# Transformer block with convolution, differential attention and a routed 32-expert MLP

A Trainium2 kernel in raw Bass, and a series of changes to it. Each change is traced through the code, then its result is given.

The kernel runs one block over 256 tokens of width 1024: adaptive norm, a gated 31-tap convolution, eight-head differential attention, then a top-4 router over 32 experts. `sp` streams weight blocks and expert chunks into the slots of `W`, `pe` multiplies into eight PSUM banks, `act_e` and `dve` evacuate and transform the results, and `pool` builds constants and splits biases into bfloat16 parts. Before the experts, banks 0 to 3 rotate by use number, with `bank_full` and `bank_free` counts ordering filling and emptying. Tokens are grouped into units of 32 slots per expert, 32 to 63 units in all, and `act_e` and `dve` each run a `Fori` over them beside `pe`'s `unit` sequence. Within a unit, `UP`, `GX`, `DOWN` and `TR` are fixed banks, and counters such as `xt_done`, `xs_ready`, `t_done` and `cmb_ready` order the engines.

## The inputs

The reference program's inputs, by name, type and shape:

~~~text
x: float32 [1, 256, 1024]
c: float32 [1, 1024]
positions: int32 [1, 256]
w_ada: float32 [1, 1024, 6144]
b_ada: float32 [1, 6144]
norm1_g: float32 [1, 1024]
w_in: float32 [1, 1024, 7168]
conv_w: float32 [1, 31, 1024]
conv_b: float32 [1, 1024]
conv_ln_g: float32 [1, 1024]
conv_ln_b: float32 [1, 1024]
w_conv_out: float32 [1, 1024, 1024]
b_conv_out: float32 [1, 1024]
q_norm_g: float32 [1, 64]
k_norm_g: float32 [1, 64]
lambda_q1: float32 [1, 64]
lambda_k1: float32 [1, 64]
lambda_q2: float32 [1, 64]
lambda_k2: float32 [1, 64]
subln_g: float32 [1, 128]
w_attn_out: float32 [1, 1024, 1024]
b_gate: float32 [1, 2048]
w_o: float32 [1, 1024, 1024]
norm2_g: float32 [1, 1024]
w_router: float32 [1, 1024, 32]
b_router: float32 [1, 32]
w_up: float32 [1, 32, 1024, 2048]
b_up: float32 [1, 32, 2048]
w_down: float32 [1, 32, 1024, 1024]
b_down: float32 [1, 32, 1024]
~~~

## The kernel

This version passes the check below. Parts that the changes do not touch are left out, as marked.

~~~python
import math
from contextlib import ExitStack
import concourse.bass as bass
from concourse import mybir
F32 = mybir.dt.float32
BF16 = mybir.dt.bfloat16
I32 = mybir.dt.int32
U32 = mybir.dt.uint32
ALU = mybir.AluOpType
ACT = mybir.ActivationFunctionType
AX = mybir.AxisListType.X
P = 128
T = 256
TT = T // P
D = 1024
KD = D // P
NB = 512
HEADS = 8
HD = 64
VD = 128
ROT = 16
HALF = ROT // 2
THETA = 500000.0
TAPS = 31
PAD = TAPS - 1
EXPERTS = 32
TOPK = 4
SLOTS = 32
UCOLS = 64
GROUPS = P // SLOTS
CHUNKS = 6
EPS = 1e-6
PARTS = 5
MEAN_AT, VAR_AT = 2, 4
ALPHA = 1.702
LIMIT = 7.0
LAM_INIT = 0.2
SUBLN = 1.0 - LAM_INIT
BLOCKF = KD * NB
RING = 6
NSLOT = 11
GATE_SLOT, VALUE_SLOT, HEAD_SLOT, CONV_SLOT, SMALL_SLOT = 6, 7, 8, 9, 10
SLOT_ORDER = (0, VALUE_SLOT, 1, HEAD_SLOT, 2, 3, CONV_SLOT, GATE_SLOT, 4, 5, SMALL_SLOT)
MASKED = -1e30
ROUTED = 4096.0
TWO_PI = 6.283185307179586
TWO_PI_HI = 6.28125
TWO_PI_MID = 0.0019350051879882812
TWO_PI_LO = 3.0199159819567e-07
ROUND = 12582912.0
PI_F = 3.1415925
def build(nc, x, c, positions, w_ada, b_ada, norm1_g, w_in, conv_w, conv_b, conv_ln_g, conv_ln_b,
# ... lines 53 to 55 left out
    with ctx:
        def sb(name, shape, dt=F32):
            return ctx.enter_context(nc.sbuf_tensor(name, shape, dt))
        def sem(name):
            return ctx.enter_context(nc.semaphore(name))
        W = sb("weights", [P, NSLOT * BLOCKF])
        def slot(i, a=0, b=BLOCKF):
            return W[:, BLOCKF * i + a:BLOCKF * i + b]
# ... lines 64 to 76 left out
        def small(shape, dt=F32):
            nonlocal carved
            size = math.prod(shape[1:])
            width = (size + 1) // 2 if dt == BF16 else size
            flat = W[0:shape[0], BLOCKF * SMALL_SLOT + carved:BLOCKF * SMALL_SLOT + carved + width]
            carved += width
            assert carved <= BLOCKF
            flat = flat if dt == F32 else flat.bitcast(dt)
            if len(shape) == 2:
                return flat
            names = "abc"[:len(shape) - 1]
            return flat.rearrange(f"p ({' '.join(names)}) -> p {' '.join(names)}", **dict(zip(names, shape[1:])))
# ... lines 89 to 143 left out
        qk_junk = small([P, T])
        bias_f = v_tok[0:96, 0, 0:NB]
        bias_b = small([96, NB], BF16)
        bsel = small([96, 6, P], BF16)
        ln_std = small([P, T])
        identb = small([P, P], BF16)
        maskb = small([P, 3 * P], BF16)
        ones = small([P, P])
        ones_b = small([P, P], BF16)
        down_b = small([EXPERTS, P], BF16)
        ex = small([P, TT, EXPERTS])
        top_neg = small([P, TT])
        wr = small([P, KD, EXPERTS])
        wr_sum = small([P, EXPERTS])
        b2 = small([P, EXPERTS])
        esum = small([P, EXPERTS])
        mod2 = small([P, 2, KD])
        thr = small([EXPERTS, T // SLOTS])
        above = small([EXPERTS, T // SLOTS])
        pos0 = small([P, TT])
        h_ss = small([P, 2, TT])
# ... lines 165 to 178 left out
        rstd = small([P, 16])
        qk_ss = small([P, 2, 8])
        aT = small([P, 384])
        smax = small([P, 2, 4])
        ssum = small([P, 2, 4])
        srec = small([P, 4])
        br_b = small([P, EXPERTS])
        top = small([P, TT, 8])
        topi = small([P, TT, 8], U32)
        topn = small([P, TT * TOPK])
        tw = small([P, TT * TOPK])
        tsum = small([P, TT])
        comb = small([P, TT, EXPERTS])
        routed = small([P, TT, EXPERTS], BF16)
        iota_e = small([P, UCOLS])
        iota_s = small([P, GROUPS, SLOTS])
        tri = small([EXPERTS, 2, 3, EXPERTS], BF16)
        m_col = small([EXPERTS, 2], BF16)
        ecol = small([3 * EXPERTS, 10])
        PS = [ctx.enter_context(nc.psum_tensor(f"bank{i}", [P, NB], F32)) for i in range(8)]
        UP, GX, DOWN, TR = PS[0], PS[1], PS[2], PS[3]
        Y = [[PS[4], PS[5]], [PS[6], PS[7]]]
# ... lines 201 to 231 left out
        UP_DONE, DOWN_DONE = chunk_used[3], chunk_used[5]
        out_left, out_right, stored, u_step = sem("out_left"), sem("out_right"), sem("stored"), sem("u_step")
        def block_of(w, col):
            return w[0, :, col:col + NB].rearrange("(k p) n -> p k n", p=P)
        def ada_block(col, i):
            return w_ada[0, :, col:col + 4 * NB].rearrange("(p k) n -> p k n", k=KD)[:, 2 * i:2 * i + 2, :]
# ... lines 238 to 257 left out
        SHIFT = (RING - len(blocks)) % RING
        def place(n):
            return (n + SHIFT) % RING
        def blk(n, k=KD):
            return W[:, place(n) * BLOCKF:(place(n) + 1) * BLOCKF].rearrange("p (k n) -> p k n", k=k)
        def parts_of(n):
            return 2 if CONV0 <= n < CONV0 + 4 else 1
        loads_before = [sum(parts_of(m) for m in range(n + 1) if place(m) == place(n)) for n in range(len(blocks))]
        used = {}
        def used_by(n, use):
            used[n] = (bank_full[use % 4], use // 4 + 1)
        def chunk_slot(e, j):
            return (CHUNKS * e + j) % NSLOT
        def chunk_landed(e, j):
            return 16 * ((CHUNKS * e + j) // NSLOT + 1)
        def wslot(e, j):
            return slot(SLOT_ORDER[chunk_slot(e, j)])
        def up_chunk(e, g):
            return wslot(e, g).rearrange("p (r n) -> p r n", r=2)
        def down_chunk(e, h):
            return wslot(e, 4 + h).rearrange("p (g r n) -> p g r n", g=2, r=2)
# ... lines 279 to 296 left out
        CONV_USE = use_of["conv", 0]
        QK_USE = use_of["qk", 0]
        V_USE = use_of["v", 0]
        QKT_USE = use_of["qkT", 0]
        ADA_USE = [use_of["ada", 0], use_of["ada", 1]]
        YC_USE = [use_of["y_conv", i] for i in range(4)]
        OT_USE = use_of["oT", 0]
        YA_USE = use_of["y_attn", 0]
        MT_USE = use_of["mixT", 0]
        WO_USE = use_of["w_o", 0]
        M2T_USE = [use_of["mod2T", i] for i in range(2)]
        X1T_USE = [use_of["x1T", i] for i in range(4)]
        LGT_USE, LG_USE, RK_USE, GA_USE, END_USE, CT_USE, UN_USE = (
            use_of[n, 0] for n in ("lgT", "logits", "rank", "gather", "ends", "combT", "units"))
        assert GA_USE % 4 == 1
        MEAN_USE, VAR_USE = use_of["mean", 0], use_of["var", 0]
        def gate_use(h):
            return use_of["gate", h]
        def aT_use(h):
            return use_of["aT", h]
        def o_use(h):
            return use_of["o", h]
# ... lines 319 to 333 left out
        def bank(use):
            return PS[use % 4]
        def full(eng, use):
            eng.wait_ge(bank_full[use % 4], use // 4 + 1)
        def freed(eng, use):
            eng.wait_ge(bank_free[use % 4], use // 4 + 1)
        def fill(pe, use):
            if use >= 4:
                pe.wait_ge(bank_free[use % 4], use // 4)
        block = ctx.enter_context(nc.Block())
        @block.sync
        def _(sp):
            sp.dma_start(cT[:], c.rearrange("b (p k) -> p (b k)", k=KD)).then_inc(in_c, 16)
            for n, src in enumerate(blocks):
                if n == 1:
                    sp.dma_start(x_tok[:], x[0].rearrange("(t p) d -> p t d", p=P)).then_inc(in_x, 16)
                if n == 2:
                    sp.wait_ge(zeroed, 1)
                    sp.dma_start(ada_bias[0:P:32, 0, :], b_ada[0, 0:4 * NB].rearrange("(g n) -> g n", g=4)).then_inc(in_rows, 16)
                if n >= RING:
                    sp.wait_ge(*used[n - RING])
                dst = blk(n, src.shape[1])
                for half in range(parts_of(n)):
                    pair = parts_of(n) == 2
                    sp.dma_start(dst[:, :, T * half:T * half + T] if pair else dst,
                                 src[:, :, half, :] if pair else src).then_inc(blk_full[place(n)], 16)
            def load_chunk(e, j):
                if j < 4:
                    src = w_up[0, e, 2 * P * j:2 * P * j + 2 * P, :].rearrange("(p r) n -> p (r n)", r=2)
                    dst = wslot(e, j)
                else:
                    src = w_down[0, e, NB * (j - 4):NB * (j - 4) + NB, :].rearrange("(g p r) n -> p g (r n)", g=2, r=2)
                    dst = wslot(e, j).rearrange("p (g n) -> p g n", g=2)
                sp.dma_start(dst, src).then_inc(w_full[chunk_slot(e, j)], 16)
            sp.wait_ge(*used[COUT0])
            load_chunk(0, 0)
            full(sp, OT_USE + 3)
            load_chunk(0, 1)
            sp.wait_ge(*used[COUT0 + 1])
            load_chunk(0, 2)
            sp.wait_ge(ebias_ready, 3 * PARTS)
            load_chunk(0, 3)
            for i in range(2):
                sp.wait_ge(*used[AOUT0 + i])
                load_chunk(0, 4 + i)
            full(sp, YA_USE + 3)
            load_chunk(1, 0)
            full(sp, MT_USE + 3)
            load_chunk(1, 1)
            for i in range(2):
                sp.wait_ge(*used[WO0 + i])
                load_chunk(1, 2 + i)
            sp.wait_ge(units_ready, 2)
            load_chunk(1, 4)
            for e in range(EXPERTS - 1):
                end = sp.value_load(unit_ends[0:1, e:e + 1], min_val=e + 1, max_val=UCOLS - 1)
                for j in range(CHUNKS):
                    n = CHUNKS * e + j + NSLOT
                    if n < CHUNKS * EXPERTS:
                        sp.wait_ge(chunk_used[j], end)
                        load_chunk(n // CHUNKS, n % CHUNKS)
            for tt in range(TT):
                for i, part_ready in enumerate((out_left, out_right)):
                    cs = slice(NB * i, NB * i + NB)
                    sp.wait_ge(part_ready, tt + 1)
                    sp.dma_start(out[0, tt * P:(tt + 1) * P, cs], x_tok[:, tt, cs]).then_inc(stored, 16)
            sp.wait_ge(stored, 16 * 2 * TT)
        @block.gpsimd
        def _(pool):
            g = nc.gpsimd
            n = 0
            def step(ins):
                nonlocal n
                n += 1
                ins.then_inc(made, 1)
                pool.wait_ge(made, n)
            step(g.memset(ones[:], 1.0))
            step(g.affine_select(out=ident[:], in_=ones[:], pattern=[[-1, P]], base=0, channel_multiplier=1,
# ... lines 412 to 415 left out
                step(g.affine_select(out=maskb[:, o:o + P], in_=maskb[:, o:o + P], pattern=[[-1, P]], base=0,
                                     channel_multiplier=1, compare_op=ALU.is_ge, fill=MASKED))
            step(g.memset(upper[:], 1.0))
            for tt in range(TT):
                step(g.affine_select(out=upper[:, tt, :], in_=upper[:, tt, :], pattern=[[1, T]], base=-P * tt,
                                     channel_multiplier=-1, compare_op=ALU.is_ge, fill=0.0))
                step(g.affine_select(out=upper[:, tt, :], in_=upper[:, tt, :], pattern=[[1, T]], base=-P * tt,
                                     channel_multiplier=-1, compare_op=ALU.not_equal, fill=ROUTED))
            step(g.memset(ones_b[:], 1.0))
            step(g.memset(down_b[:], -float(SLOTS)))
            step(g.tensor_tensor(esum[:], ident[:, 0:EXPERTS], ident[:, EXPERTS:2 * EXPERTS], ALU.add))
            for i in (2, 3):
                step(g.tensor_tensor(esum[:], esum[:], ident[:, EXPERTS * i:EXPERTS * i + EXPERTS], ALU.add))
            step(g.iota(thr[:], pattern=[[SLOTS, T // SLOTS]], base=0, channel_multiplier=0,
                        allow_small_or_imprecise_dtypes=True))
            step(g.memset(thr[:, 0:1], -1.0))
            step(g.memset(tri[:], 1.0))
            for i, op in enumerate((ALU.is_ge, ALU.is_gt)):
                step(g.affine_select(out=tri[:, i, :, :], in_=tri[:, i, :, :], pattern=[[0, 3], [1, EXPERTS]], base=0,
# ... lines 435 to 446 left out
            step(g.memset(u_conv[:, :, 0:PAD], 0.0))
            pool.wait_ge(in_rowsb, 16 * 6)
            m = 0
            def part(ins, sem_, n):
                ins.then_inc(sem_, 1)
                pool.wait_ge(sem_, n)
            def parts(dst, src, rest, sem_, n):
                part(g.tensor_copy(dst[0:96, :], src[0:96, :]), sem_, n + 1)
                part(g.tensor_tensor(rest[0:96, :], src[0:96, :], dst[0:96, :], ALU.subtract), sem_, n + 2)
                for q in (1, 2):
                    rows = slice(32 * q, 32 * q + 32)
                    part(g.tensor_copy(dst[rows, :], rest[rows, :]), sem_, n + 2 + q)
                part(g.tensor_tensor(dst[64:96, :], rest[64:96, :], dst[64:96, :], ALU.subtract), sem_, n + PARTS)
            parts(bias_b, bias_f, bias_f, bias_step, 0)
            for gi in range(2):
                pool.wait_ge(bank_free[ADA_USE[gi] % 4], ADA_USE[gi] // 4 + 1)
            pool.wait_ge(sc_full, HEADS)
            for piece in range(3):
                src = b_up[0, :, D * piece:D * piece + D] if piece < 2 else b_down[0]
                dst = ebias[:, D * piece:D * piece + D]
                for q in range(3):
                    pool.dma_start(ebias_f[32 * q:32 * q + 32, :], src).then_inc(in_eb, 16)
                if piece == 0:
                    pool.wait_ge(swish_ready, KD)
                    for i in range(2):
                        for q in range(4):
                            pool.dma_start(gate1[32 * q:32 * q + 32, NB * i:NB * i + NB],
                                           modrow2[32 * i:32 * i + 32, 0, :]).then_inc(mod_ready, 16)
                        for q in range(2):
                            pool.dma_start(gate2[64 * i + 32 * q:64 * i + 32 * q + 32, :],
                                           modrow2[64 + 32 * i:96 + 32 * i, 1, :]).then_inc(mod_ready, 16)
                    pool.wait_ge(mod_ready, 16 * 12)
                pool.wait_ge(in_eb, 48 * (piece + 1))
                parts(dst, ebias_f, ebias_r, ebias_ready, PARTS * piece)
            pool.wait_ge(bank_full[LGT_USE % 4], LGT_USE // 4 + 1)
            g.memset(Cmb, 0.0).then_inc(cmb_ready, 1)
            g.memset(oe, 0.0).then_inc(oe_ready, 1)
        MADE = 1 + 1 + 1 + 1 + 2 + 1 + 2 * TT + 2 + 3 + 2 + (1 + 2) + (1 + 3) + 1 + 1 + HALF + 1
        @block.scalar
        def _(act_e):
            s = nc.scalar
            def load(dst, src, into):
                act_e.dma_start(dst, src).then_inc(into, 16)
            act_e.wait_ge(in_c, 16)
            s.activation(c_sig[:], cT[:], ACT.Sigmoid).then_inc(act_step, 1)
            act_e.wait_ge(zeroed, 1)
            taps_by_tile = conv_w[0].rearrange("w (k p) -> (w k) p", p=P)
# ... lines 494 to 501 left out
            for tt in range(TT):
                s.activation(buf_k[:, tt, :], x_tok[:, tt, :], ACT.Square, accum_out=ssq[:, tt:tt + 1]).then_inc(x_ssq, 1)
            act_e.wait_ge(x_ssq, TT)
            act_e.wait_ge(zeroed, 1)
            s.activation(rstd[:, 0:TT], ssq[:, 0:TT], ACT.Sqrt, scale=1.0 / D, bias=eps[:]).then_inc(x_ssq, 1)
            act_e.wait_ge(xT_done, 2)
            act_e.wait_ge(bank_free[MT1_USE % 4], MT1_USE // 4 + 1)
            for k in range(4):
                s.activation(h1T[:, k, :], PS[4 + k // 2][:, T * (k % 2):T * (k % 2) + T], ACT.Identity,
                             scale=mod1[:, 1, k:k + 1], bias=mod1[:, 0, k:k + 1]).then_inc(h1T_low, 1)
            for i, w in enumerate((lambda_q1, lambda_k1, lambda_q2, lambda_k2)):
                load(lam_in[:, i, :], w.to_broadcast([P, HD]), in_small)
# ... lines 514 to 517 left out
            def glu_gate(k):
                full(act_e, CONV_USE + k)
                if k >= 2:
                    freed(act_e, CONV_USE + k - 2)
                s.activation(sg_conv[:, k % 2, :], bank(CONV_USE + k)[:, T:2 * T], ACT.Sigmoid).then_inc(glu_sig, 1)
# ... lines 523 to 536 left out
            act_e.wait_ge(lam_arg, 1)
            s.activation(lam[:, 2:4], lam[:, 0:2], ACT.Exp).then_inc(lam_arg, 1)
            for k in range(3, KD):
                glu_gate(k)
# ... lines 541 to 557 left out
            def keep_aT(h):
                use = aT_use(h)
                full(act_e, use)
                s.copy(aT[:], bank(use)[:, 0:384]).then_inc(bank_free[use % 4], 1)
# ... lines 562 to 567 left out
            for h in range(HEADS):
                par = h % 2
                act_e.wait_ge(s_max, h + 1)
                for part in range(2):
                    sc = PS[4 + 2 * par + part]
                    for blk_q, (a, b) in enumerate(((0, P), (P, 3 * P))):
                        at = 2 * blk_q + part
                        s.activation(pr[:, par, part, a:b], sc[:, a:b], ACT.Exp, scale=HD ** -0.5,
                                     bias=smax[:, par, at:at + 1], accum_out=ssum[:, par, at:at + 1]).then_inc(exp_done, 1)
                if h:
                    keep_aT(h - 1)
                use = gate_use(h)
                full(act_e, use)
                s.copy(gates[:, h % 2, NB * (h // 2):NB * (h // 2) + NB], bank(use)[:, :]).then_inc(bank_free[use % 4], 1)
                if h:
                    attended(h - 1)
# ... lines 584 to 586 left out
                if h == VAR_AT:
                    full(act_e, VAR_USE)
                    s.activation(ln_std[:], bank(VAR_USE)[:, 0:T], ACT.Sqrt, scale=1.0 / D, bias=eps[:]).then_inc(
                        bank_free[VAR_USE % 4], 1)
                if h == VAR_AT + 1:
                    act_e.wait_ge(ln_ready, 1)
                    for k in range(KD):
                        s.activation(u_conv[:, k, 0:T], conv_acc[:, k, :], ACT.Sigmoid, scale=cols[:, 8 + k:9 + k],
                                     bias=cols[:, 16 + k:17 + k]).then_inc(sw_sig, 1)
            keep_aT(HEADS - 1)
            attended(HEADS - 1)
            act_e.wait_ge(o_ready, 2 * HEADS)
            s.activation(rstd[:], ssq[:], ACT.Sqrt, scale=1.0 / VD, bias=eps[:]).then_inc(o_ready, 1)
            for tt in range(TT):
                s.activation(gates[:, tt, :], gates[:, tt, :], ACT.Sigmoid).then_inc(gate_ready, 1)
# ... lines 602 to 610 left out
            def square(tt, half):
# ... lines 612 to 614 left out
                s.activation(junk, x_tok[:, tt, NB * half:NB * half + NB], ACT.Square,
                             accum_out=h_ss[:, half, tt:tt + 1]).then_inc(h_sq, 1)
            def keep_x1T(i):
                tt, half = i // 2, i % 2
                full(act_e, X1T_USE[i])
                s.copy(x1T[:, 4 * half:4 * half + 4, P * tt:P * tt + P],
                       bank(X1T_USE[i])[:, :].rearrange("p (k t) -> p k t", k=4)).then_inc(bank_free[X1T_USE[i] % 4], 1)
# ... lines 622 to 625 left out
            square(1, 1)
            act_e.wait_ge(h_rms, 1)
            act_e.wait_ge(h_sq, 4)
            for tt in range(TT):
                s.activation(rstd2[:, tt:tt + 1], h_ss[:, 1, tt:tt + 1], ACT.Sqrt, scale=1.0 / D,
                             bias=h_bias[:, tt:tt + 1]).then_inc(h_rms, 1)
            full(act_e, LGT_USE)
            s.copy(lgT_sb, bank(LGT_USE)[:, 0:T]).then_inc(bank_free[LGT_USE % 4], 1)
            act_e.wait_ge(lg_ready, 1)
            for tt in range(TT):
                s.activation(tw[:, TOPK * tt:TOPK * tt + TOPK], top[:, tt, 0:TOPK], ACT.Exp, bias=top_neg[:, tt:tt + 1],
                             accum_out=tsum[:, tt:tt + 1]).then_inc(tw_ready, 1)
                s.activation(ex[:, tt, :], lg[:, tt, :], ACT.Exp, bias=top_neg[:, tt:tt + 1]).then_inc(tw_ready, 1)
            act_e.wait_ge(gathered, 1)
            s.copy(xg, GX[:, 0:T]).then_inc(xs_ready, 1)
            full(act_e, CT_USE)
            s.copy(combT, bank(CT_USE)[0:EXPERTS, 0:T]).then_inc(bank_free[CT_USE % 4], 1)
            act_e.wait_ge(units_ready, 2)
            count = act_e.value_load(unit_ends[0:1, EXPERTS - 1:EXPERTS], min_val=EXPERTS, max_val=UCOLS - 1)
            with act_e.Fori(0, count) as u:
                act_e.wait_ge(glu_ready, u + 1)
                s.activation(sg, glu, ACT.Sigmoid, scale=ALPHA).then_inc(sg_ready, 1)
                act_e.wait_ge(gathered, u + 2)
                s.copy(xg, GX[:, 0:T]).then_inc(xs_ready, 1)
                act_e.wait_ge(t_done, u + 1)
                s.copy(actT, TR[:, 0:T].rearrange("p (r s) -> p r s", r=2)).then_inc(actT_ready, 1)
                s.copy(Cmb, TR[:, T:2 * T]).then_inc(cmb_ready, 1)
            for tt in range(TT):
                act_e.wait_ge(combined, 2 * tt + 2)
                s.copy(x_tok[:, tt, NB:D], Y[tt][1][:, :]).then_inc(out_right, 1)
        @block.vector
        def _(dve):
            v = nc.vector
            n = 0
            def step(ins):
                nonlocal n
                n += 1
                ins.then_inc(dve_step, 1)
                dve.wait_ge(dve_step, n)
# ... lines 665 to 669 left out
            v.tensor_tensor(c_act[:], c_sig[:].unsqueeze(2).to_broadcast([P, KD, 32]),
                            cT[:].unsqueeze(2).to_broadcast([P, KD, 32]), ALU.mult).then_inc(c_ready, 1)
            dve.wait_ge(x_ssq, TT + 1)
            step(v.reciprocal(rstd[:, 0:TT], rstd[:, 0:TT]))
            for tt in range(TT):
                v.tensor_scalar(h1[:, tt, :], x_tok[:, tt, :], rstd[:, tt:tt + 1], None, ALU.mult).then_inc(xn_ready, 1)
            full(dve, CWT_USE)
            v.tensor_copy(convw[:], bank(CWT_USE)[:, 0:KD * TAPS]).then_inc(
                bank_free[CWT_USE % 4], 1)
            full(dve, CLT_USE)
            step(v.tensor_copy(cols[:], bank(CLT_USE)[:, 0:48]))
            v.tensor_scalar(cols[:, 25:26], cols[:, 24:25], SUBLN, None, ALU.mult).then_inc(bank_free[CLT_USE % 4], 1)
            dve.wait_ge(in_rows, 16)
            full(dve, M1_USE)
# ... lines 684 to 696 left out
            def ada_row(gi):
                use = ADA_USE[gi]
                dve.wait_ge(in_rows2, 64)
                full(dve, use)
                v.tensor_tensor(modrow2[:, gi, :], bank(use)[:, :], ada_bias[:, 1 + gi, :], ALU.add).then_inc(bank_free[use % 4], 1)
            def glu_tile(k):
                use = CONV_USE + k
                dve.wait_ge(glu_sig, k + 1)
                v.tensor_tensor(u_conv[:, k, PAD:PAD + T], bank(use)[:, 0:T], sg_conv[:, k % 2, :],
                                ALU.mult).then_inc(bank_free[use % 4], 1)
            def tap(k, w):
                at = KD * w + k
                return convw[:, at:at + 1]
# ... lines 710 to 801 left out
            def columns(gi, first):
                return bank(M2T_USE[gi])[:, :].rearrange("p (h r q z) -> p q h r z", h=2, r=2, q=4)[:, first:first + 2, :, :, 0]
# ... lines 804 to 817 left out
            def swish(k):
                dve.wait_ge(sw_sig, k + 1)
                step(v.tensor_scalar(conv_acc[:, k, :], conv_acc[:, k, :], cols[:, 8 + k:9 + k], cols[:, 16 + k:17 + k],
                                     ALU.mult, ALU.add))
                v.tensor_tensor(conv_acc[:, k, :], conv_acc[:, k, :], u_conv[:, k, 0:T], ALU.mult).then_inc(swish_ready, 1)
# ... lines 823 to 879 left out
            v.tensor_tensor(wr_sum[0:1, :], wr_sum[0:1, :], br_b[0:1, :], ALU.add).then_inc(ws_ready, 1)
            v.tensor_tensor(wr[:], wr[:], mod2[:, 1, :].unsqueeze(2).to_broadcast([P, KD, EXPERTS]), ALU.mult).then_inc(ws_ready, 1)
            dve.wait_ge(gate_ready, TT)
            for i in range(4):
# ... lines 884 to 925 left out
            for tt in range(TT):
                ins = v.max_index(topi[:, tt, :], top[:, tt, :], lg[:, tt, :])
            step(ins)
            step(v.tensor_copy(topn[:].rearrange("p (t k) -> p t k", t=TT), topi[:, :, 0:TOPK]))
            places = (P, TT * TOPK, EXPERTS)
            step(v.tensor_tensor(comb4, iota_e[:, 0:EXPERTS].unsqueeze(1).to_broadcast(places),
                                 topn[:].unsqueeze(2).to_broadcast(places), ALU.is_equal))
            v.tensor_reduce(routed[:], comb4.rearrange("p (t k) e -> p t e k", t=TT), axis=AX,
                            op=ALU.max).then_inc(routed_ready, 1)
            v.tensor_scalar(top_neg[:], top[:, :, 0], -1.0, None, ALU.mult).then_inc(lg_ready, 1)
            full(dve, RK_USE)
            v.tensor_scalar(pos0[:], bank(RK_USE)[:, T + 4:T + 4 + TT], -ROUTED, None, ALU.add).then_inc(pos0_ready, 1)
            step(v.tensor_copy(ecol[0:EXPERTS, 0:1], bank(RK_USE)[0:EXPERTS, T:T + 1]))
            dve.wait_ge(pos0_ready, 1)
            for tt in range(TT):
                ins = v.tensor_scalar(pick[:, tt, :], place_s[:, 0, :], pos0[:, tt:tt + 1], rstd2[:, tt:tt + 1],
                                      ALU.is_equal, ALU.mult)
            ins.then_inc(pick_ready, 1)
            e = slice(0, EXPERTS)
            step(v.tensor_scalar(above[:], thr[:], ecol[e, 0:1], None, ALU.is_lt))
            step(v.tensor_reduce(ecol[e, 1:2], above[:], axis=AX, op=ALU.add))
            v.tensor_copy(m_col[:, 0:1], ecol[e, 1:2]).then_inc(m_ready, 1)
            v.tensor_scalar(rankT, bank(RK_USE)[0:EXPERTS, 0:T], -ROUTED, None, ALU.add).then_inc(bank_free[RK_USE % 4], 1)
            dve.wait_ge(tw_ready, 2 * TT)
            step(v.reciprocal(tsum[:], tsum[:]))
            for tt in range(TT):
                ins = v.scalar_tensor_tensor(comb[:, tt, :], ex[:, tt, :], tsum[:, tt:tt + 1], routed[:, tt, :], ALU.mult, ALU.mult)
            ins.then_inc(comb_ready, 1)
            full(dve, END_USE)
            step(v.tensor_copy(unit_ends[:], bank(END_USE)[0:1, 32:32 + EXPERTS]))
            v.tensor_copy(ecol[:, 3:5], bank(END_USE)[0:3 * EXPERTS, 0:2]).then_inc(bank_free[END_USE % 4], 1)
            freed(dve, END_USE)
            step(v.tensor_scalar(u_end, iota_e[0:3 * EXPERTS, :], ecol[:, 3:4], None, ALU.is_ge))
            step(v.scalar_tensor_tensor(onehot, iota_e[0:3 * EXPERTS, :], ecol[:, 4:5], u_end, ALU.is_ge, ALU.subtract))
            v.tensor_copy(onehot_b, onehot).then_inc(oh_ready, 1)
            v.scalar_tensor_tensor(ubase, iota_e[e, :], ecol[e, 4:5], onehot[e, :], ALU.subtract, ALU.mult).then_inc(oh_ready, 1)
            v.tensor_copy(sel, onehot[:, 0:1].to_broadcast([3 * EXPERTS, SLOTS])).then_inc(sel_ready, 1)
            def apply_mod(link, at, done):
                seen = GX[:, T:2 * T].rearrange("p (r g s) -> p r g s", r=2, g=GROUPS)
                to = xgT.rearrange("p r (g s) -> p r g s", g=GROUPS)
                link(v.tensor_tensor(to, seen, xg_scale.unsqueeze(3).to_broadcast([P, 2, GROUPS, SLOTS]), ALU.mult), at)
                v.tensor_tensor(to, to, xg_shift.unsqueeze(3).to_broadcast([P, 2, GROUPS, SLOTS]), ALU.add).then_inc(done, 1)
            dve.wait_ge(xt_done, 1)
            apply_mod(lambda ins, at: step(ins), 0, xm_ready)
            full(dve, UN_USE)
            b = bank(UN_USE)
            v.tensor_copy(upos, b[:, 0:TT * UCOLS].rearrange("p (t u) -> p t u", t=TT)).then_inc(units_ready, 1)
            v.tensor_copy(uwt, b[:, 128:128 + TT * UCOLS].rearrange("p (t u) -> p t u", t=TT)).then_inc(units_ready, 1)
            dve.wait_ge(units_ready, 2)
            def make_pick(u):
                for tt in range(TT):
                    ins = v.tensor_scalar(pick[:, tt, :], place_s[:, 0, :], upos[:, tt, bass.ds(u, 1)], rstd2[:, tt:tt + 1],
                                          ALU.is_equal, ALU.mult)
                ins.then_inc(pick_ready, 1)
            def make_sel(u):
                v.tensor_copy(sel, onehot[:, bass.ds(u, 1)].to_broadcast([3 * EXPERTS, SLOTS])).then_inc(sel_ready, 1)
            count = dve.value_load(unit_ends[0:1, EXPERTS - 1:EXPERTS], min_val=EXPERTS, max_val=UCOLS - 1)
            PER_UNIT = 3
            with dve.Fori(0, count) as u:
                def link(ins, k):
                    ins.then_inc(u_step, 1)
                    dve.wait_ge(u_step, u * PER_UNIT + k)
                dve.wait_ge(xt_done, u + 1)
                for tt in range(TT):
                    ins = v.tensor_scalar(pickw[:, tt, :], place_s.rearrange("p a s -> p (a s)"),
                                          upos[:, tt, bass.ds(u, 1)], uwt[:, tt, bass.ds(u, 1)],
                                          ALU.is_equal, ALU.mult)
                ins.then_inc(pickw_ready, 1)
                make_pick(u + 1)
                dve.wait_ge(UP_DONE, u + 1)
                pairs = UP[:, :].rearrange("p (f two) -> p f two", two=2)
                v.tensor_scalar(glu, pairs[:, :, 0], LIMIT, None, ALU.min).then_inc(glu_ready, 1)
                link(v.tensor_scalar(lin, pairs[:, :, 1], LIMIT, -LIMIT, ALU.min, ALU.max), 1)
                dve.wait_ge(glu_ready, u + 1)
# ... lines 1000 to 1003 left out
                make_sel(u + 1)
                dve.wait_ge(xt_done, u + 2)
                apply_mod(link, 3, xm_ready)
                dve.wait_ge(DOWN_DONE, u + 1)
                v.tensor_tensor(oe, DOWN[:, :], gate2, ALU.mult).then_inc(oe_ready, 1)
            for tt in range(TT):
                dve.wait_ge(combined, 2 * tt + 1)
                v.tensor_copy(x_tok[:, tt, 0:NB], Y[tt][0][:, :]).then_inc(out_left, 1)
        @block.tensor
        def _(pe):
            t = nc.tensor
            def wait_block(n):
                pe.wait_ge(blk_full[place(n)], 16 * loads_before[n])
            def ada_rows(use, n0, i):
                wait_block(n0 + i)
                for k in (2 * i, 2 * i + 1):
                    for gi in range(4):
                        ins = t.matmul(bank(use)[32 * gi:32 * gi + 32, :], c_act[:, k, :], blk(n0 + i, 2)[:, k % 2, NB * gi:NB * gi + NB],
                                       start=(k == 0), stop=(k == KD - 1))
                ins.then_inc(*((ada_done, 1) if i < 3 else (bank_full[use % 4], 1)))
            pe.wait_ge(c_ready, 1)
            for i in range(3):
                ada_rows(M1_USE, 0, i)
            pe.wait_ge(made, MADE)
            pe.wait_ge(in_cols, 16 * 9)
            rest = TAPS * KD - P
            t.transpose(bank(CWT_USE)[:, 0:P], convw_rows[:, 0, :], ident[:])
            t.transpose(bank(CWT_USE)[:, P:P + rest], convw_rows[0:rest, 1, :], ident[0:rest, 0:rest]).then_inc(bank_full[CWT_USE % 4], 1)
            t.transpose(bank(CLT_USE)[:, 0:40], col_rows[:, :], ident[0:40, 0:40])
            for r in range(2):
                ins = t.transpose(bank(CLT_USE)[:, 40 + 4 * r:44 + 4 * r], norm2_rows.rearrange("p (c r) -> p r c", r=2)[:, r, :],
                                  ident[0:4, 0:4])
            ins.then_inc(bank_full[CLT_USE % 4], 1)
            pe.wait_ge(xn_ready, TT)
            for k in range(KD):
# ... lines 1039 to 1161 left out
            def conv_out(i):
                if i % 2 == 0:
                    wait_block(COUT0 + i // 2)
                proj(YC_USE[i], conv_acc, i % 2, COUT0 + i // 2, 4 + i // 2)
# ... lines 1166 to 1183 left out
            for i in range(4):
# ... lines 1185 to 1187 left out
                for k in range(4):
                    kk = 4 * (i % 2) + k
                    ins = t.transpose(bank(use)[:, P * k:P * k + P], gates[:, i // 2, P * kk:P * kk + P], ident[:])
                ins.then_inc(bank_full[use % 4], 1)
            wait_block(WO0)
            wait_block(WO0 + 1)
            for i in range(4):
# ... lines 1195 to 1200 left out
                for k in range(KD):
                    ins = t.matmul(bank(use)[:, :], mixT[:, k, P * tt:P * tt + P], blk(n)[:, k, :],
                                   start=(k == 0), stop=(k == KD - 1))
                ins.then_inc(bank_full[use % 4], 1)
            def turn_x1(i):
                use, tt, half = X1T_USE[i], i // 2, i % 2
                fill(pe, use)
                for j in range(4):
                    kk, r = 2 * half + j // 2, j % 2
                    ins = t.transpose(bank(use)[:, P * j:P * j + P],
                                      x_tok[:, tt, T * kk:T * kk + T].rearrange("p (c r) -> p r c", r=2)[:, r, :], ident[:])
                ins.then_inc(bank_full[use % 4], 1)
            def seed(tt, i):
                t.matmul(Y[tt][i][:, :], ident[:], x_tok[:, tt, NB * i:NB * i + NB], start=True, stop=True, skip_group_check=True)
# ... lines 1215 to 1221 left out
            for r in range(2):
                for g in range(GROUPS):
                    ins = t.matmul(bank(LGT_USE)[EXPERTS * g:EXPERTS * g + EXPERTS, 0:T], wr[:, 2 * g + r, :], x1T[:, 2 * g + r, :],
                                   start=(r == 0), stop=(r == 1))
            ins.then_inc(bank_full[LGT_USE % 4], 1)
            fill(pe, RK_USE)
            t.matmul(bank(RK_USE)[:, T + EXPERTS:T + 2 * EXPERTS], ones[:], wr_sum[:], start=True, stop=True).then_inc(b2_done, 1)
            fill(pe, LG_USE)
            freed(pe, LGT_USE)
            for tt in range(TT):
                ins = t.matmul(bank(LG_USE)[:, EXPERTS * tt:EXPERTS * tt + EXPERTS], lgT_sb[:, P * tt:P * tt + P], esum[:],
                               start=True, stop=True)
            ins.then_inc(bank_full[LG_USE % 4], 1)
            seed(0, 1)
            seed(1, 0)
            seed(1, 1)
            pe.wait_ge(routed_ready, 1)
            b = bank(RK_USE)
            for j in range(TT):
                for tt in range(j + 1):
                    t.matmul(b[:, T + 4 + j:T + 5 + j], upper[:, tt, P * j:P * j + P], routed[:, tt, 0:1], start=(tt == 0), stop=(tt == j))
            for tt in range(TT):
                t.matmul(b[0:EXPERTS, T:T + 1], routed[:, tt, :], ones_b[:, 0:1], start=(tt == 0), stop=(tt == TT - 1))
            for tt in range(TT):
                ins = t.matmul(b[0:EXPERTS, 0:T], routed[:, tt, :], upper[:, tt, :], start=(tt == 0), stop=(tt == TT - 1))
            ins.then_inc(bank_full[RK_USE % 4], 1)
            def gather():
                for tt in range(TT):
                    for g in range(GROUPS):
                        ins = t.matmul(GX[SLOTS * g:SLOTS * g + SLOTS, 0:T], pick[:, tt, :], x_tok[:, tt, T * g:T * g + T],
                                       start=(tt == 0), stop=(tt == TT - 1))
                ins.then_inc(gathered, 1)
            def transpose_halves(bank_, at, src):
                for r in range(2):
                    ins = t.transpose(bank_[:, at + P * r:at + P * r + P], src.rearrange("p (c r) -> p r c", r=2)[:, r, :], ident[:])
                return ins
            def combine(done=None):
                for tt in range(TT):
                    for i in range(2):
# ... lines 1261 to 1265 left out
            def bias_rows(bank_, groups, col):
                for n_, g in enumerate(groups):
                    t.matmul(bank_[SLOTS * g:SLOTS * g + SLOTS, :], sel, ebias[:, col + NB * n_:col + NB * n_ + NB],
                             start=True, stop=False)
# ... lines 1270 to 1278 left out
            t.matmul(bank(END_USE)[0:1, 32:32 + EXPERTS], m_col[:, 0:1], tri[:, 0, 0, :],
                     start=True, stop=True).then_inc(bank_full[END_USE % 4], 1)
            pe.wait_ge(xs_ready, 1)
            transpose_halves(GX, T, xg).then_inc(xt_done, 1)
            pe.wait_ge(comb_ready, 1)
            fill(pe, CT_USE)
            for tt in range(TT):
                ins = t.transpose(bank(CT_USE)[0:EXPERTS, P * tt:P * tt + P], comb[:, tt, :], ident[:])
            ins.then_inc(bank_full[CT_USE % 4], 1)
            pe.wait_ge(oh_ready, 2)
            fill(pe, UN_USE)
            b = bank(UN_USE)
            t.matmul(b[:, 0:TT * UCOLS].rearrange("p (t u) -> p t u", t=TT), down_b[:],
                     ubase.unsqueeze(1).to_broadcast([EXPERTS, TT, UCOLS]), start=True, stop=False)
            for tt in range(TT):
                t.matmul(b[:, UCOLS * tt:UCOLS * tt + UCOLS], rankT[:, P * tt:P * tt + P], onehot_b[e, :], start=False,
                         stop=(tt == TT - 1))
            freed(pe, CT_USE)
            for tt in range(TT):
                ins = t.matmul(b[:, P + UCOLS * tt:P + UCOLS * tt + UCOLS], combT[:, P * tt:P * tt + P], onehot[e, :],
                               start=True, stop=True)
            ins.then_inc(bank_full[UN_USE % 4], 1)
            pe.wait_ge(ebias_ready, 3 * PARTS)
            pe.wait_ge(units_ready, 2)
            def unit(e, u):
                pe.wait_ge(xm_ready, u + 1)
                pe.wait_ge(sel_ready, u + 1)
                bias_rows(UP, range(GROUPS), 0)
                for j in range(4):
                    w = up_chunk(e, j)
                    pe.wait_ge(w_full[chunk_slot(e, j)], chunk_landed(e, j))
                    for r in range(2):
                        for g in range(GROUPS):
                            ins = t.matmul(UP[SLOTS * g:SLOTS * g + SLOTS, :], xgT[:, r, SLOTS * j:SLOTS * j + SLOTS],
                                           w[:, r, NB * g:NB * g + NB], start=False, stop=(j == 3 and r == 1))
                    ins.then_inc(chunk_used[j], 1)
                pe.wait_ge(oe_ready, u + 1)
                pe.wait_ge(cmb_ready, u + 1)
                combine()
                bias_rows(DOWN, (0, 2), 2 * D)
                pe.wait_ge(pick_ready, u + 2)
                gather()
                pe.wait_ge(pickw_ready, u + 1)
                for tt in range(TT):
                    t.transpose(TR[:, T + P * tt:T + P * tt + P], pickw[:, tt, :], ident[:])
                pe.wait_ge(act_ready, u + 1)
                transpose_halves(TR, 0, act).then_inc(t_done, 1)
                pe.wait_ge(xs_ready, u + 2)
                transpose_halves(GX, T, xg).then_inc(xt_done, 1)
                pe.wait_ge(actT_ready, u + 1)
                for h in range(2):
                    w = down_chunk(e, h)
                    pe.wait_ge(w_full[chunk_slot(e, 4 + h)], chunk_landed(e, 4 + h))
                    for g in range(2):
                        at = SLOTS * (2 * h + g)
                        for i in range(2):
                            for r in range(2):
                                rows = slice(SLOTS * (2 * i + r), SLOTS * (2 * i + r) + SLOTS)
                                ins = t.matmul(DOWN[rows, :], actT[:, r, at:at + SLOTS], w[:, g, r, NB * i:NB * i + NB],
                                               start=(r == 1 and h == 0 and g == 0), stop=(h == 1 and g == 1))
                    ins.then_inc(chunk_used[4 + h], 1)
# ... lines 1340 to 1345 left out
            pe.wait_ge(xm_ready, begin + 1)
            pe.wait_ge(cmb_ready, begin + 1)
            pe.wait_ge(oe_ready, begin + 1)
            combine(combined)
_INS = ['x', 'c', 'positions', 'w_ada', 'b_ada', 'norm1_g', 'w_in', 'conv_w', 'conv_b', 'conv_ln_g', 'conv_ln_b',
        'w_conv_out', 'b_conv_out', 'q_norm_g', 'k_norm_g', 'lambda_q1', 'lambda_k1', 'lambda_q2', 'lambda_k2',
        'subln_g', 'w_attn_out', 'b_gate', 'w_o', 'norm2_g', 'w_router', 'b_router', 'w_up', 'b_up', 'w_down', 'b_down']
def kernel(**inputs):
# ... lines 1354 to 1358 left out
    for name in _INS:
        a = _np.ascontiguousarray(inputs[name])
        arrays[f"in_{name}"] = a
        args.append(nc.dram_tensor(f"in_{name}", a.shape, mybir.dt.from_np(a.dtype), kind="ExternalInput").ap())
    args.append(nc.dram_tensor("out_0", (1, T, D), F32, kind="ExternalOutput").ap())
# ... lines 1364 to 1367 left out
~~~

## The check

Each version is built for the chip and then run in the instruction-level simulator with its race detector on. The run must end, and the outputs must be finite and agree with the reference within bounds. A version can fail by a data race (a PSUM bank conflict among them), a semaphore race, a deadlock, NaN or inf, wrong values, a read of memory that it has not written, or a refusal by the build. The simulator fills memory that was never written with NaN and refuses most reads of bytes that still belong to an earlier tile.

## Change 1, to the kernel above

~~~diff
--- before.py
+++ after.py
@@ -150,9 +150,6 @@
         maskb = small([P, 3 * P], BF16)
         ones = small([P, P])
         ones_b = small([P, P], BF16)
-        down_b = small([EXPERTS, P], BF16)
-        ex = small([P, TT, EXPERTS])
-        top_neg = small([P, TT])
         wr = small([P, KD, EXPERTS])
         wr_sum = small([P, EXPERTS])
         b2 = small([P, EXPERTS])
@@ -185,6 +182,7 @@
         br_b = small([P, EXPERTS])
         top = small([P, TT, 8])
         topi = small([P, TT, 8], U32)
+        topf = small([P, TT * TOPK])
         topn = small([P, TT * TOPK])
         tw = small([P, TT * TOPK])
         tsum = small([P, TT])
@@ -422,7 +420,6 @@
                 step(g.affine_select(out=upper[:, tt, :], in_=upper[:, tt, :], pattern=[[1, T]], base=-P * tt,
                                      channel_multiplier=-1, compare_op=ALU.not_equal, fill=ROUTED))
             step(g.memset(ones_b[:], 1.0))
-            step(g.memset(down_b[:], -float(SLOTS)))
             step(g.tensor_tensor(esum[:], ident[:, 0:EXPERTS], ident[:, EXPERTS:2 * EXPERTS], ALU.add))
             for i in (2, 3):
                 step(g.tensor_tensor(esum[:], esum[:], ident[:, EXPERTS * i:EXPERTS * i + EXPERTS], ALU.add))
@@ -478,10 +475,7 @@
                     pool.wait_ge(mod_ready, 16 * 12)
                 pool.wait_ge(in_eb, 48 * (piece + 1))
                 parts(dst, ebias_f, ebias_r, ebias_ready, PARTS * piece)
-            pool.wait_ge(bank_full[LGT_USE % 4], LGT_USE // 4 + 1)
-            g.memset(Cmb, 0.0).then_inc(cmb_ready, 1)
-            g.memset(oe, 0.0).then_inc(oe_ready, 1)
-        MADE = 1 + 1 + 1 + 1 + 2 + 1 + 2 * TT + 2 + 3 + 2 + (1 + 2) + (1 + 3) + 1 + 1 + HALF + 1
+        MADE = 1 + 1 + 1 + 1 + 2 + 1 + 2 * TT + 1 + 3 + 2 + (1 + 2) + (1 + 3) + 1 + 1 + HALF + 1
         @block.scalar
         def _(act_e):
             s = nc.scalar
@@ -632,10 +626,7 @@
             full(act_e, LGT_USE)
             s.copy(lgT_sb, bank(LGT_USE)[:, 0:T]).then_inc(bank_free[LGT_USE % 4], 1)
             act_e.wait_ge(lg_ready, 1)
-            for tt in range(TT):
-                s.activation(tw[:, TOPK * tt:TOPK * tt + TOPK], top[:, tt, 0:TOPK], ACT.Exp, bias=top_neg[:, tt:tt + 1],
-                             accum_out=tsum[:, tt:tt + 1]).then_inc(tw_ready, 1)
-                s.activation(ex[:, tt, :], lg[:, tt, :], ACT.Exp, bias=top_neg[:, tt:tt + 1]).then_inc(tw_ready, 1)
+            s.activation(tw[:], topf[:], ACT.Exp).then_inc(tw_ready, 1)
             act_e.wait_ge(gathered, 1)
             s.copy(xg, GX[:, 0:T]).then_inc(xs_ready, 1)
             full(act_e, CT_USE)
@@ -932,7 +923,8 @@
                                  topn[:].unsqueeze(2).to_broadcast(places), ALU.is_equal))
             v.tensor_reduce(routed[:], comb4.rearrange("p (t k) e -> p t e k", t=TT), axis=AX,
                             op=ALU.max).then_inc(routed_ready, 1)
-            v.tensor_scalar(top_neg[:], top[:, :, 0], -1.0, None, ALU.mult).then_inc(lg_ready, 1)
+            v.tensor_tensor(topf[:].rearrange("p (t k) -> p t k", t=TT), top[:, :, 0:TOPK],
+                            top[:, :, 0:1].to_broadcast([P, TT, TOPK]), ALU.subtract).then_inc(lg_ready, 1)
             full(dve, RK_USE)
             v.tensor_scalar(pos0[:], bank(RK_USE)[:, T + 4:T + 4 + TT], -ROUTED, None, ALU.add).then_inc(pos0_ready, 1)
             step(v.tensor_copy(ecol[0:EXPERTS, 0:1], bank(RK_USE)[0:EXPERTS, T:T + 1]))
@@ -946,11 +938,15 @@
             step(v.tensor_reduce(ecol[e, 1:2], above[:], axis=AX, op=ALU.add))
             v.tensor_copy(m_col[:, 0:1], ecol[e, 1:2]).then_inc(m_ready, 1)
             v.tensor_scalar(rankT, bank(RK_USE)[0:EXPERTS, 0:T], -ROUTED, None, ALU.add).then_inc(bank_free[RK_USE % 4], 1)
-            dve.wait_ge(tw_ready, 2 * TT)
+            dve.wait_ge(tw_ready, 1)
+            by_tile = tw[:].rearrange("p (t k) -> p t k", t=TT)
+            step(v.tensor_reduce(tsum[:], by_tile, axis=AX, op=ALU.add))
             step(v.reciprocal(tsum[:], tsum[:]))
-            for tt in range(TT):
-                ins = v.scalar_tensor_tensor(comb[:, tt, :], ex[:, tt, :], tsum[:, tt:tt + 1], routed[:, tt, :], ALU.mult, ALU.mult)
-            ins.then_inc(comb_ready, 1)
+            step(v.tensor_tensor(by_tile, by_tile, tsum[:].unsqueeze(2).to_broadcast([P, TT, TOPK]), ALU.mult))
+            dve.wait_ge(routed_ready, 1)
+            step(v.tensor_tensor(comb4, comb4, tw[:].unsqueeze(2).to_broadcast(places), ALU.mult))
+            v.tensor_reduce(comb[:], comb4.rearrange("p (t k) e -> p t e k", t=TT), axis=AX,
+                            op=ALU.add).then_inc(comb_ready, 1)
             full(dve, END_USE)
             step(v.tensor_copy(unit_ends[:], bank(END_USE)[0:1, 32:32 + EXPERTS]))
             v.tensor_copy(ecol[:, 3:5], bank(END_USE)[0:3 * EXPERTS, 0:2]).then_inc(bank_free[END_USE % 4], 1)
@@ -958,8 +954,9 @@
             step(v.tensor_scalar(u_end, iota_e[0:3 * EXPERTS, :], ecol[:, 3:4], None, ALU.is_ge))
             step(v.scalar_tensor_tensor(onehot, iota_e[0:3 * EXPERTS, :], ecol[:, 4:5], u_end, ALU.is_ge, ALU.subtract))
             v.tensor_copy(onehot_b, onehot).then_inc(oh_ready, 1)
-            v.scalar_tensor_tensor(ubase, iota_e[e, :], ecol[e, 4:5], onehot[e, :], ALU.subtract, ALU.mult).then_inc(oh_ready, 1)
             v.tensor_copy(sel, onehot[:, 0:1].to_broadcast([3 * EXPERTS, SLOTS])).then_inc(sel_ready, 1)
+            step(v.tensor_scalar(u_end[e, :], iota_e[e, :], ecol[e, 4:5], -float(SLOTS), ALU.subtract, ALU.mult))
+            v.tensor_tensor(ubase, u_end[e, :], onehot[e, :], ALU.mult).then_inc(oh_ready, 1)
             def apply_mod(link, at, done):
                 seen = GX[:, T:2 * T].rearrange("p (r g s) -> p r g s", r=2, g=GROUPS)
                 to = xgT.rearrange("p r (g s) -> p r g s", g=GROUPS)
@@ -972,6 +969,8 @@
             v.tensor_copy(upos, b[:, 0:TT * UCOLS].rearrange("p (t u) -> p t u", t=TT)).then_inc(units_ready, 1)
             v.tensor_copy(uwt, b[:, 128:128 + TT * UCOLS].rearrange("p (t u) -> p t u", t=TT)).then_inc(units_ready, 1)
             dve.wait_ge(units_ready, 2)
+            v.memset(Cmb, 0.0).then_inc(cmb_ready, 1)
+            v.memset(oe, 0.0).then_inc(oe_ready, 1)
             def make_pick(u):
                 for tt in range(TT):
                     ins = v.tensor_scalar(pick[:, tt, :], place_s[:, 0, :], upos[:, tt, bass.ds(u, 1)], rstd2[:, tt:tt + 1],
@@ -1288,7 +1287,7 @@
             pe.wait_ge(oh_ready, 2)
             fill(pe, UN_USE)
             b = bank(UN_USE)
-            t.matmul(b[:, 0:TT * UCOLS].rearrange("p (t u) -> p t u", t=TT), down_b[:],
+            t.matmul(b[:, 0:TT * UCOLS].rearrange("p (t u) -> p t u", t=TT), ones_b[0:EXPERTS, :],
                      ubase.unsqueeze(1).to_broadcast([EXPERTS, TT, UCOLS]), start=True, stop=False)
             for tt in range(TT):
                 t.matmul(b[:, UCOLS * tt:UCOLS * tt + UCOLS], rankT[:, P * tt:P * tt + P], onehot_b[e, :], start=False,
~~~

The change rebuilds the top-k softmax weights from `topf`, `tw` and `comb4`, folds the factor `-SLOTS` into `ubase`, and moves the zeroing of `Cmb` and `oe` from `pool` to `dve`. Two things are to be checked: whether the in-place product in `comb4` starts only after the reduction into `routed` has read it, and whether `ubase` holds its scaled values exactly for the matmul with `ones_b`.

The reduction with `op=ALU.max` reads `comb4` and writes `routed`, and its completion raises `routed_ready`. The in-place product on `comb4` stands behind `dve.wait_ge(routed_ready, 1)`, so it starts after that read has ended. Its other input is ordered too: `topf` raises `lg_ready`, the single `ACT.Exp` raises `tw_ready` to 1, and the sum, reciprocal and scaling each pass through `step`.

`thr` holds -1, 32, ..., 224, so an expert owns 1 to 8 units and, inside its span, `iota_e` minus the first unit is 0 to 7. Before masking, `u_end` reaches at most 32 * 63 = 2016 in magnitude, six significant bits. After the product with `onehot`, `ubase` holds multiples of 32 from 0 to -224, exact even in bfloat16. Multiplying by ones therefore gives the same sums as -32 did. `oh_ready` still receives two increments.

The two memsets follow `units_ready` at 2 and bring `cmb_ready` and `oe_ready` to 1, unit 0's counts. `MADE` drops by one together with the `down_b` memset.

Verdict: it passes the check.

Result: the version passed the check.

## Change 2, on top of change 1

~~~diff
--- before.py
+++ after.py
@@ -1323,7 +1323,11 @@
                 pe.wait_ge(act_ready, u + 1)
                 transpose_halves(TR, 0, act).then_inc(t_done, 1)
                 pe.wait_ge(xs_ready, u + 2)
-                transpose_halves(GX, T, xg).then_inc(xt_done, 1)
+                transpose_halves(GX, T, xg)
+                pe.wait_ge(pickw_ready, u + 1)
+                for tt in range(TT):
+                    ins = t.transpose(GX[:, P * tt:P * tt + P], pickw[:, tt, :], ident[:])
+                ins.then_inc(xt_done, 1)
                 pe.wait_ge(actT_ready, u + 1)
                 for h in range(2):
                     w = down_chunk(e, h)
~~~

The change makes `unit` also transpose `pickw` into `GX[:, 0:T]`, after the `xg` transposes, and moves the `xt_done` increment to the last of these. Two things are to be checked: whether the copy of `GX[:, 0:T]` into `xg` has finished before the new transposes overwrite those columns, and whether `pickw` stays unchanged until its second set of transposes has read it.

`act_e` copies `GX[:, 0:T]` into `xg` once before its loop and once per trip, each copy raising `xs_ready`; trip `u` brings it to `u + 2`. `pe` passes `pe.wait_ge(xs_ready, u + 2)` before either set of transposes into `GX`, so the copy is complete when columns 0 to 255 are overwritten. The other reader of that bank, `apply_mod` on `dve`, finished its previous read before `xm_ready` reached `u + 1`, which `pe` awaited on entering `unit`. Its next read waits for `xt_done` at `u + 2`, now raised by the last of four transposes. The Trainium skill's page "TensorE: Matmul & The Clock Gate" states that matmuls complete in program order, so that increment covers all four.

`dve` writes `pickw` in trip `u` and raises `pickw_ready` to `u + 1`. It writes `pickw` again in trip `u + 1`, behind `dve.wait_ge(xt_done, u + 1)` with the index advanced, which is `u + 2`. The second set of transposes has read it by then. The repeated `pickw_ready` wait asks for a count already reached earlier in the same unit.

Verdict: it passes the check.

Result: the version passed the check.

## Change 3, on top of change 2

~~~diff
--- before.py
+++ after.py
@@ -640,7 +640,8 @@
                 s.copy(xg, GX[:, 0:T]).then_inc(xs_ready, 1)
                 act_e.wait_ge(t_done, u + 1)
                 s.copy(actT, TR[:, 0:T].rearrange("p (r s) -> p r s", r=2)).then_inc(actT_ready, 1)
-                s.copy(Cmb, TR[:, T:2 * T]).then_inc(cmb_ready, 1)
+                act_e.wait_ge(xt_done, u + 2)
+                s.copy(Cmb, GX[:, 0:T]).then_inc(cmb_ready, 1)
             for tt in range(TT):
                 act_e.wait_ge(combined, 2 * tt + 2)
                 s.copy(x_tok[:, tt, NB:D], Y[tt][1][:, :]).then_inc(out_right, 1)
@@ -971,6 +972,7 @@
             dve.wait_ge(units_ready, 2)
             v.memset(Cmb, 0.0).then_inc(cmb_ready, 1)
             v.memset(oe, 0.0).then_inc(oe_ready, 1)
+            dve.wait_ge(ebias_ready, 3 * PARTS)
             def make_pick(u):
                 for tt in range(TT):
                     ins = v.tensor_scalar(pick[:, tt, :], place_s[:, 0, :], upos[:, tt, bass.ds(u, 1)], rstd2[:, tt:tt + 1],
@@ -1297,7 +1299,6 @@
                 ins = t.matmul(b[:, P + UCOLS * tt:P + UCOLS * tt + UCOLS], combT[:, P * tt:P * tt + P], onehot[e, :],
                                start=True, stop=True)
             ins.then_inc(bank_full[UN_USE % 4], 1)
-            pe.wait_ge(ebias_ready, 3 * PARTS)
             pe.wait_ge(units_ready, 2)
             def unit(e, u):
                 pe.wait_ge(xm_ready, u + 1)
@@ -1317,9 +1318,6 @@
                 bias_rows(DOWN, (0, 2), 2 * D)
                 pe.wait_ge(pick_ready, u + 2)
                 gather()
-                pe.wait_ge(pickw_ready, u + 1)
-                for tt in range(TT):
-                    t.transpose(TR[:, T + P * tt:T + P * tt + P], pickw[:, tt, :], ident[:])
                 pe.wait_ge(act_ready, u + 1)
                 transpose_halves(TR, 0, act).then_inc(t_done, 1)
                 pe.wait_ge(xs_ready, u + 2)
~~~

The change copies `Cmb` from `GX[:, 0:T]` after `xt_done`, drops the `pickw` transposes into `TR`, and moves the `ebias_ready` wait from `pe` to `dve`. Two things are to be checked: whether every `bias_rows` read of `ebias` is still ordered after `pool` finishes writing it, and whether `GX[:, 0:T]` keeps the transposed `pickw` until the `Cmb` copy has read it.

`pool` writes `ebias` in three pieces, five increments each, so it is complete at `ebias_ready` 15. Ahead of its first read in unit 0, `pe` now waits for `units_ready` 2, `xm_ready` 1 and `sel_ready` 1. All of these are raised by `dve` lines above the new `dve.wait_ge(ebias_ready, 3 * PARTS)`, so none of them stands behind that wait. `pe` can then enter `bias_rows(UP, range(GROUPS), 0)` and read columns 0 to 511 of `ebias` while `pool`'s `g.tensor_copy(dst[0:96, :], src[0:96, :])` of piece 0 is still writing columns 0 to 1023. `sp` waits for 15 before `load_chunk(0, 3)`, but `pe` waits for that chunk only after these matmuls; in unit 0 it orders `bias_rows(DOWN, ...)` alone.

The transposed `pickw` does survive: the next `gather` follows `cmb_ready` at `u + 2`, which the copy raises. A second fault remains, since that copy and `apply_mod` both read bank 1 after `xt_done` reaches `u + 2`, unordered between `act_e` and `dve`. The unordered `ebias` read opens unit 0 and is met first.

Verdict: it fails with a data race.

Result: the version failed with a data race.

~~~text
RaceCondition: Single-core race (core 0)
READ(late) without proper synchronization with prior op WRITE(late) which is Pool instruction #61, but this READ is only synchronized with Pool instructions through #45.
Prior Instruction I-902 :  PL TensorCopy wait:S[in_eb]>=48 out=[dt.bfloat16@late_set:[[3072, 96], [1, 1024]]] in=[dt.float32@weights_set+32768:[[45056, 96], [1, 1024]]]  update:S[ebias_ready]++1
Current Instruction I-3407 :  PE Matmult wait:S[sel_ready]>=R[PE_tmp_3403] out=[dt.float32@bank0_set:[[512, 32], [1, 512]]] in=[dt.bfloat16@late_set:[[3072, 96], [1, 512]], dt.bfloat16@u_conv_set+1152:[[4576, 96], [1, 32]]] start_tensor_calc=True stop_tensor_calc=False tile_size=(128, 32) tile_position=(0, 0) 
~~~

## Change 4, on top of change 1

~~~diff
--- before.py
+++ after.py
@@ -640,7 +640,8 @@
                 s.copy(xg, GX[:, 0:T]).then_inc(xs_ready, 1)
                 act_e.wait_ge(t_done, u + 1)
                 s.copy(actT, TR[:, 0:T].rearrange("p (r s) -> p r s", r=2)).then_inc(actT_ready, 1)
-                s.copy(Cmb, TR[:, T:2 * T]).then_inc(cmb_ready, 1)
+                act_e.wait_ge(xt_done, u + 2)
+                s.copy(Cmb, GX[:, 0:T]).then_inc(cmb_ready, 1)
             for tt in range(TT):
                 act_e.wait_ge(combined, 2 * tt + 2)
                 s.copy(x_tok[:, tt, NB:D], Y[tt][1][:, :]).then_inc(out_right, 1)
~~~

The change makes `act_e` wait for `xt_done` at `u + 2` and copy `Cmb` from `GX[:, 0:T]` instead of `TR[:, T:2 * T]`. Two things are to be checked: whether `GX[:, 0:T]` holds the transposed `pickw` when the copy reads it, and whether `xt_done` reaches `u + 2` without needing the `cmb_ready` increment that follows the wait.

In the version it starts from, `pe` transposes `pickw` into `TR[:, T:2 * T]`. `GX[:, 0:T]` is written by `gather()`, the product of `pick` and `x_tok`, so the copy would put gathered token rows into `Cmb`. Those values are wrong, but they would show only when outputs are compared.

For `xt_done`, `pe` in unit `u` needs `xs_ready` at `u + 2`, which `act_e` raises earlier in the same trip. `cmb_ready` at `u + 2` is asked for only after unit `u`. The wait completes, with no circle.

What that wait releases decides. `GX` is `PS[1]`, one 2048-byte bank. When `xt_done` reaches `u + 2`, `act_e` reads bytes 0 to 1023 on 128 partitions, while `dve`, past its own `dve.wait_ge(xt_done, u + 2)`, reads bytes 1024 to 2047 in `apply_mod`. Neither engine waits for the other between that increment and its read. The Trainium skill's page "PSUM — Partial Sum Buffer" states that two engines on one bank and quadrant collide, two reads included. This arises in trip 0, long before any comparison of outputs.

Verdict: it fails with a data race.

Result: the version failed with a data race.

~~~text
PsumBankConflict: PSUM bank conflict (core 0): Activation READ(bank1) and the earlier DVE READ(bank1) both use PSUM bank 1, partitions 0-31, and nothing orders them: the earlier instruction is DVE instruction #580 and engine Activation is only synchronized with DVE instructions through #578. Two engines may not access one 2048-byte PSUM bank within the same 32-partition quadrant at the same time, reads included and whether or not their bytes overlap (here partitions 0-127 on DVE and 0-127 on Activation): the bank is one single-ported RAM per partition and the hardware does not arbitrate. On trn2 the NEFF runs to completion and NRT reports TRAINIUM_NC_ERROR_TYPE_PSUM_COLLISION (NRT_EXEC_COMPLETED_WITH_ERR, code 1004), a colliding read can return corrupted data and a colliding Activation or DVE write is mostly dropped; measured for every pairing of a PE write, an Activation read or write and a DVE read or write in one block, clean across quadrants and across banks. Order the two with a semaphore wait, or put them on different banks. (neuron-cc's scheduler fences such pairs, in a pass concourse does not run; Tile serializes the accesses to each PSUM bank.)
[cut]
~~~
